# A change to a kernel

A Trainium2 kernel in raw Bass. Each change is traced through the code before it is run; then its result is given, and at the end why.

## The inputs

From the reference program:

~~~python
D_MODEL = 2048
BATCH = 1
SEQ = 256
DEPTH = 1
GRID_W = 64
CTX_LEN = 256
EPS = 1e-6
MLA_HEADS = 8
MLA_NOPE = 128
MLA_ROPE = 64
MLA_V = 128
MLA_Q_RANK = 512
MLA_KV_RANK = 512
MLA_SCALE = (MLA_NOPE + MLA_ROPE) ** -0.5
ROPE_BASE = 10000.0
NA_HEADS = 4
NA_HEAD_DIM = 128
NA_KH = 8
NA_KW = 16
NA_SCALE = NA_HEAD_DIM ** -0.5
FN_GROUPS = 4
FN_CH = 128
MLA_WIDTH = MLA_HEADS * MLA_V
NA_WIDTH = NA_HEADS * NA_HEAD_DIM
FN_WIDTH = FN_GROUPS * FN_CH
MIX_WIDTH = MLA_WIDTH + NA_WIDTH + FN_WIDTH
IN_SPLITS = (MLA_Q_RANK, MLA_KV_RANK, MLA_ROPE, NA_WIDTH, NA_WIDTH, NA_WIDTH, FN_WIDTH)
IN_COLS = sum(IN_SPLITS)
D_FF = 5632
CONV_W = 3
Q_BLOCK = 128
HEAD_DIM = 64
A_Q_HEADS = 16
A_KV_HEADS = 4
A_GROUP = A_Q_HEADS // A_KV_HEADS
WINDOW = 128
B_HEADS = 16
BLOCK = 128
D_FF_2 = ((8 * D_MODEL // 3 + 255) // 256) * 256
A_Q_W = A_Q_HEADS * HEAD_DIM
A_KV_W = A_KV_HEADS * HEAD_DIM
B_W = B_HEADS * HEAD_DIM
IN_WIDTH = sum(IN_SPLITS_2)
_drawn_inputs = setup_inputs
def setup_inputs(seed=0):
    out = dict(first_inputs(seed))
    for name, value in second_inputs(seed + 1).items():
        if name != "x":
            out[name + "_2"] = value
    return out
def setup_inputs(seed=0):
    import zlib
    import numpy as np
    out = dict(_drawn_inputs(seed))
    spreads = {}
    factors = {'g_attn': 7.577,
     'g_ffn': 3.292,
     'g_q': 8.0,
     'g_kv': 8.0,
     'na_rpb': 8.0,
     'conv_b': 4.058,
     'norm_mix_g_2': 5.144,
     'sink_logits_2': 17.777,
     'norm_ffn_g_2': 4.065,
     'norm_final_g_2': 7.653}
    for name, (base, spread) in spreads.items():
        noise = np.random.default_rng([zlib.crc32(name.encode()), seed]).standard_normal(out[name].shape)
        drawn = base * np.exp(spread * noise) if base else spread * noise
        out[name] = __import__('jax').numpy.asarray(drawn.astype(out[name].dtype))
    for name, factor in factors.items():
        out[name] = (out[name] * factor).astype(out[name].dtype)
    return out
~~~

## The kernel

This version passes the check below. Parts that the changes do not touch are left out, as marked.

~~~python
from contextlib import ExitStack
import numpy as np
import concourse.bass as bass
from concourse import mybir
F32 = mybir.dt.float32
F32R = mybir.dt.float32r
ALU = mybir.AluOpType
ACT = mybir.ActivationFunctionType
AX_X = mybir.AxisListType.X
P = 128
D = 2048
T = 256
KT = D // P
FF = 5632
FT = FF // P
R = 4
RR = 6
LEAD = R
LAG = 2
CH = 1024
GW = 512
CPG = KT // 2
EPS = 1e-6
BIG = 1e30
MLA_H, NOPE, ROPE, VD, RANK = 8, 128, 64, 128, 512
RT = RANK // P
MLA_SCALE = (NOPE + ROPE) ** -0.5
NA_H, NA_ROWS, GRID_W, NA_KH, NA_KW = 4, 4, 64, 8, 16
# ... lines 29 to 44 left out
CHUNKS = []
# ... lines 46 to 58 left out
N_CHUNKS = len(CHUNKS)
AT = {q: c for c, q in enumerate(CHUNKS)}
BASE = {s: AT[(s, 0)] for s in dict.fromkeys(q[0] for q in CHUNKS)}
# ... lines 62 to 79 left out
SEQ = []
for _c in range(N_CHUNKS):
    SEQ.append(("weights", _c))
    for _ in range(EXTRA.get(_c, 0)):
        SEQ.append(("extra", sum(q[0] == "extra" for q in SEQ)))
POS = {q: i for i, q in enumerate(SEQ)}
FIRST_EXTRA = {}
_n = 0
for _c in range(N_CHUNKS):
    FIRST_EXTRA[_c] = _n
    _n += EXTRA.get(_c, 0)
OUT_K = [0, 1, 2, 3, 6, 7, 4, 5]
TURN = 2 * CPG
SUMS = {}
N_SUMS = 0
for _s, _n in (("out", 8), ("up", 88), ("down", 16), ("qa", 8), ("kva", 2), ("qkb", 16),
# ... lines 96 to 101 stand in the diff
for _s, _n in (("kva", 2), ("vb", 4)):
    ROWS[_s] = N_ROWS
    N_ROWS += _n
NORM = {}
_t = 0
for _i, (_s, _n) in enumerate((("ffn", KT), ("fin", KT), ("mix2", KT), ("ffn2", KT), ("fin2", KT))):
    NORM[_s] = (_t, 0, _i, _n)
    _t += 0 if _s == "fin" else _n
def host_tables():
# ... lines 111 to 143 left out
    tri = (k >= q).astype(f)
    stick = np.concatenate([strict, np.zeros((P, P), f), strict, tri], axis=1)
    qi, ki = np.arange(P)[:, None], np.arange(2 * P)[None, :]
    dist = P + qi - ki
# ... lines 148 to 154 stand in the diff
            return ctx.enter_context(nc.semaphore(name))
        top = [-(-nc.sbuf_base // 32) * 32]
        def place(name, shape, dt=F32, at=None):
            size = 4 * int(np.prod(shape[1:]))
            if at is None:
                at = top[0]
                top[0] += -(-size // 32) * 32
            assert at + size <= nc.sbuf_usable_end, (name, at + size - nc.sbuf_usable_end)
            return nc.alloc_sbuf_tensor_at(name, shape, dt, offset=at), at
        K1 = 1024
        raw, _ = place("raw", [P, RR, CH])
        hi, _ = place("hi", [P, R, CH], F32R)
        lo, _ = place("lo", [P, R, CH], F32R)
        x, home = place("x", [P, KT, T])
        tmp, tmp_at = place("tmp", [P, 4, T])
        base, _ = place("base", [P, 2 * P + 2])
        ident, ones, pick = base[:, 0:P], base[:, P:2 * P], base[0:4, 2 * P:2 * P + 2]
        vecs, _ = place("vecs", [P, NV])
        cvec, _ = place("cvec", [P, 2, KT])
        csil, _ = place("csil", [P, KT, 2])
        csplit, _ = place("csplit", [P, KT, 4], F32R)
        mrows, _ = place("mrows", [P, 2, 2 * P])
        first_mod, _ = place("first_mod", [P, KT, 4])
        first_gain, _ = place("first_gain", [P, KT, 2])
        late_part, _ = place("late_part", [P, 4 * KT, 2])
        late, _ = place("late", [P, 4 * KT])
        ffn_gain, _ = place("ffn_gain", [P, KT])
        mask, _ = place("mask", [P, GRID_W])
        std, _ = place("std", [P, T])
        rinv, _ = place("rinv", [P, 2, T])
        small, _ = place("small", [P, 8 * 24])
# ... lines 186 to 188 left out
        pair, both_at = place("pair", [P, KT, 2, T], F32R)
        reg = top[0]
        assert reg + 96 * K1 <= nc.sbuf_usable_end, reg + 96 * K1 - nc.sbuf_usable_end
        both, _ = place("both", [P, KT, 2, 2, T], F32R, both_at)
        holes, _ = place("holes", [P, 2 * KT, 2, T], F32, both_at)
        xc, _ = place("xc", [P, KT, 2, T], at=reg + 32 * K1)
        kn, _ = place("kn", [P, NA_H, 2, T], at=reg + 32 * K1)
        vn, _ = place("vn", [P, 4, GW], at=reg + 40 * K1)
        cqn, _ = place("cqn", [P, RT, 2, T], F32R, reg + 48 * K1)
        qn, _ = place("qn", [P, NA_H, T], at=reg + 48 * K1)
        f_sb, _ = place("f_sb", [P, 2, GW], at=reg + 52 * K1)
        bias, _ = place("bias", [P, NA_H, 2, T], at=reg + 56 * K1)
        ckvn, _ = place("ckvn", [P, RT, 2, 2 * T], F32R, reg + 64 * K1)
        prob, _ = place("prob", [P, 2, 2, 2 * T], at=reg + 64 * K1)
        probT, _ = place("probT", [P, 2, 4, T], at=reg + 72 * K1)
        c_bc, _ = place("c_bc", [P, D], at=reg + 80 * K1)
        qnope, _ = place("qnope", [P, MLA_H, T], at=home)
        qrope, _ = place("qrope", [P, MLA_H // 2, T], at=home + 8 * K1)
        kre, _ = place("kre", [P, 2, T], at=home + 12 * K1)
        kro, _ = place("kro", [P, 2, T], at=home + 14 * K1)
        dft, _ = place("dft", [P, 4 * T + 2 * P], at=reg)
        wfn, _ = place("wfn", [P, FN_G, P], at=reg + 5 * K1)
        uv, _ = place("uv", [P, FN_G, 2 * T], at=reg + 7 * K1)
        spec, _ = place("spec", [P, FN_G, T], at=reg + 15 * K1)
        hid, _ = place("hid", [P, FT, 2, T], F32R, reg)
        sq_acc, _ = place("sq_acc", [P, 2, 2, T], at=reg + 88 * K1)
        sq_slot, _ = place("sq_slot", [P, 2, 2, T], at=reg + 92 * K1)
        gate, _ = place("gate", [P, 4, T], at=reg + 88 * K1)
        val, _ = place("val", [P, 4, T], at=reg + 92 * K1)
        qa, _ = place("qa", [P, PAIRS, T], at=reg)
        ka, _ = place("ka", [P, 2, T], at=reg + 8 * K1)
        va, _ = place("va", [P, 2, A_KV * HD], at=reg + 10 * K1)
        qkb, _ = place("qkb", [P, 2 * PAIRS, T], at=reg + 12 * K1)
        vb, _ = place("vb", [P, 2, B_H * HD], at=reg + 28 * K1)
        gates, _ = place("gates", [P, 2 * KT, T], at=reg + 36 * K1)
        W3 = 3 * P
        sa, _ = place("sa", [P, 2, 2, W3], at=reg + 68 * K1)
        saT, _ = place("saT", [P, 2, 2, W3], at=reg + 74 * K1)
        sp_, _ = place("sp_", [P, 2, 2, W3], at=reg + 80 * K1)
        zb, _ = place("zb", [P, 3, 2, W3], at=reg + 86 * K1)
# ... lines 229 to 234 stand in the diff
            o = VEC[name][0] + i
            return vecs[:, o:o + n]
        def half(bank, i):
            return ps[:, bank, i * T:(i + 1) * T]
# ... lines 239 to 247 left out
        x_again, stored = sem("x_again"), sem("stored")
        hi_ready, lo_ready, weights_used, extra_used = sem("hi_ready"), sem("lo_ready"), sem("weights_used"), sem("extra_used")
# ... lines 250 to 271 left out
        sums_ready, rows_copied, resid = sem("sums_ready"), sem("rows_copied"), sem("resid")
        sq_piece, sq_added, sq_sum, mix_ms, x_between = (sem("sq_piece"), sem("sq_added"), sem("sq_sum"), sem("mix_ms"),
                                                         sem("x_between"))
        std_ready, rinv_ready, scaled, norm_hi, norm_lo = (sem("std_ready"), sem("rinv_ready"), sem("scaled"),
# ... lines 276 to 280 left out
        m_hi, m_lo = sem("m_hi"), sem("m_lo")
        sw_scores, sw_biased, sw_max, sw_neg = sem("sw_scores"), sem("sw_biased"), sem("sw_max"), sem("sw_neg")
        sw_exps, sw_sum, sw_probs, sw_flip, sw_flipc = (sem("sw_exps"), sem("sw_sum"), sem("sw_probs"),
                                                       sem("sw_flip"), sem("sw_flipc"))
        sb_z, sb_zb, sb_ln, sb_sp, sb_suffix, sb_d, sb_a = (sem("sb_z"), sem("sb_zb"), sem("sb_ln"), sem("sb_sp"),
# ... lines 286 to 291 stand in the diff
        def split_view(part, c, k, n):
            return part[:, c % R, 0:k * n].rearrange("p (k n) -> p k n", k=k)
        def split_hi(e, a, b):
            for c in range(a, min(b, N_CHUNKS)):
                p = POS[("weights", c)]
                e.wait_ge(landed[p % RR], 16 * (p // RR + 1))
                if c >= R:
                    e.wait_ge(weights_used, c - R + 1)
                if CHUNKS[c][0] == "kr":
                    src = raw_of(p)[:, 0:CH // 2].rearrange("p (k n) -> p k n", n=ROPE)
                    dst = hi[:, c % R, :].rearrange("p (k j n) -> p k j n", j=2, n=ROPE)
                    e.activation(dst[:, :, 0], src, ACT.Copy)
                    e.activation(dst[:, :, 1], src, ACT.Copy).then_inc(hi_ready, 1)
                else:
                    e.activation(hi[:, c % R, :], raw_of(p), ACT.Copy).then_inc(hi_ready, 1)
        def split_lo(e, a, b):
            for c in range(a, min(b, N_CHUNKS)):
                p = POS[("weights", c)]
                e.wait_ge(hi_ready, c + 1)
                if CHUNKS[c][0] == "kr":
                    src = raw_of(p)[:, 0:CH // 2].rearrange("p (k n) -> p k n", n=ROPE)
                    dst = lo[:, c % R, :].rearrange("p (k j n) -> p k j n", j=2, n=ROPE)
                    top_ = hi[:, c % R, :].rearrange("p (k j n) -> p k j n", j=2, n=ROPE)
                    e.tensor_tensor(dst[:, :, 0], src, top_[:, :, 0].bitcast(F32), ALU.subtract)
                    e.tensor_tensor(dst[:, :, 1], src, top_[:, :, 1].bitcast(F32), ALU.subtract).then_inc(lo_ready, 1)
                else:
                    e.tensor_tensor(lo[:, c % R, :], raw_of(p), hi[:, c % R, :].bitcast(F32), ALU.subtract)\
                        .then_inc(lo_ready, 1)
                for i in range(FIRST_EXTRA[c], FIRST_EXTRA[c] + EXTRA.get(c, 0)):
                    late_dot(e, i)
        def late_dot(e, i):
# ... lines 323 to 326 left out
            e.tensor_tensor_reduce(out=raw_of(p), in0=raw_of(p), in1=c_bc[:, (i % 2) * CH:(i % 2 + 1) * CH], scale=1.0,
                                   scalar=0.0, op0=ALU.mult, op1=ALU.add,
                                   accum_out=late_part[:, i // 2, i % 2:i % 2 + 1]).then_inc(extra_used, 1)
        def late_bias(e, which):
            a, b = {"gt1": (0, KT), "second": (KT, 3 * KT), "gt2": (3 * KT, 4 * KT)}[which]
            n = {"gt1": 1, "second": 2, "gt2": 3}[which]
            e.wait_ge(extra_used, LATE_BY[which])
            e.tensor_tensor(late[:, a:b], late_part[:, a:b, 0], late_part[:, a:b, 1], ALU.add).then_inc(late_sum, 1)
# ... lines 335 to 342 stand in the diff
                    kt = ch * kpc + k
                    if need is not None:
                        need(kt)
                    last = jobs(kt, split_view(hi, c, kpc, w)[:, k], split_view(lo, c, kpc, w)[:, k],
                                kt == 0, kt == n_chunks * kpc - 1)
                last.then_inc(weights_used, 1)
        def features(e, bank, whi, wlo, act, first, last):
            out = ps[:, bank, :]
            both_ = act.rearrange("p s t -> p (s t)")
            if first:
                e.matmul(out, whi, both_, start=True, stop=False)
                return e.matmul(out[:, T:2 * T], wlo, act[:, 0, :], start=False, stop=False)
            e.matmul(out[:, T:2 * T], wlo, act[:, 0, :], start=False, stop=False)
            return e.matmul(out, whi, both_, start=False, stop=last)
        def three(e, out, whi, wlo, ahi, alo, first, last):
            e.matmul(out, whi, ahi, start=first, stop=False, skip_group_check=True)
            e.matmul(out, whi, alo, start=False, stop=False, skip_group_check=True)
            return e.matmul(out, wlo, ahi, start=False, stop=last, skip_group_check=True)
        def tokens(e, out, whi, wlo, ahi, alo, first, last):
            e.matmul(out, alo, whi, start=first, stop=False)
            e.matmul(out, ahi, wlo, start=False, stop=False)
# ... lines 364 to 369 stand in the diff
            e.dma_start(base[:], base_tab).then_inc(s_base, 16)
            def load(p):
                if p >= RR:
                    kind, i = SEQ[p - RR]
                    if kind == "weights":
                        e.wait_ge(lo_ready, i + 1)
# ... lines 376 to 386 left out
                load(4 + i)
            for p in range(8, 24):
                load(p)
            e.dma_start(c_bc[:], c_bc_d).then_inc(s_cbc, 16)
# ... lines 391 to 401 stand in the diff
        def square(e, n, src, scale=None):
            if n >= 2:
                e.wait_ge(sq_added, n - 1)
            if scale is None:
                e.activation(sq_slot[:, n % 2], src, ACT.Square).then_inc(sq_piece, 1)
            else:
                e.activation(sq_slot[:, n % 2, 0], src[:, 0], ACT.Square, scale=scale[:, 0:1])
                e.activation(sq_slot[:, n % 2, 1], src[:, 1], ACT.Square, scale=scale[:, 1:2]).then_inc(sq_piece, 1)
        def add_square(e, n, acc, first, apart=1):
            e.wait_ge(sq_piece, n + 1)
            if first:
                e.tensor_copy(acc, sq_slot[:, n % 2]).then_inc(sq_added, 1)
            else:
                e.wait_ge(sq_added, n + 1 - apart)
                e.tensor_tensor(acc, acc, sq_slot[:, n % 2], ALU.add).then_inc(sq_added, 1)
        def sum_squares(e, n, acc, bank):
            e.wait_ge(sq_added, n)
            for k in range(2):
                m = e.matmul(ps[:, bank, 0:T], ones, acc[:, k, :], start=(k == 0), stop=(k == 1))
            m.then_inc(sq_sum, 1)
        def root(e, name):
            idx, n = NORM[name][2], NORM[name][3]
            e.wait_ge(sq_sum, N_SUM[name])
            if idx >= 1:
                e.wait_ge(rinv_ready, idx)
            e.activation(std[:], ps[:, STAT[name], 0:T], ACT.Sqrt, bias=vec("eps"), scale=1.0 / (n * P))\
                .then_inc(std_ready, 1)
        def inv_rms(e, name, slot=0):
            idx = NORM[name][2]
            e.wait_ge(std_ready, idx + 1)
            e.reciprocal(rinv[:, slot, :], std[:]).then_inc(rinv_ready, 1)
            e.wait_ge(rinv_ready, idx + 1)
        def norm_scale(e, name, t, src, g, slot=0, out=None):
            if out is None:
                out = tmp[:, t % 4, :]
            e.scalar_tensor_tensor(out=out, in0=src, scalar=g, in1=rinv[:, slot, :], op0=ALU.mult, op1=ALU.mult)\
                .then_inc(scaled, 1)
# ... lines 439 to 477 left out
        RES = {"out": 0, "down": 16, "out2": 32, "down2": 48}
# ... lines 479 to 496 left out
        def _(e):
# ... lines 498 to 507 left out
            def first_hi(kt):
# ... lines 509 to 511 left out
                for v in range(2):
                    e.activation(t[:, v, :], t[:, v, :], ACT.Identity, bias=first_mod[:, kt, 2 + v:3 + v],
                                 scale=first_gain[:, kt, v:v + 1]).then_inc(xc_mod, 1)
# ... lines 515 to 559 left out
            for m in range(RT):
# ... lines 561 to 564 left out
                dst = sq_acc[:, 1] if m == 0 else sq_slot[:, (m - 1) % 2]
# ... lines 566 to 585 left out
            e.activation(rinv[:].rearrange("p s t -> p (s t)"), ps[:, 0, :], ACT.Sqrt, bias=vec("eps"),
                         scale=1.0 / RANK).then_inc(c_std, 1)
# ... lines 588 to 594 left out
            for r in range(NA_ROWS):
                a0 = NA_KH - 1 - r
                src = rpb[:, :, a0:a0 + NA_ROWS, :].rearrange("w h a c -> w h (a c)")
# ... lines 598 to 600 left out
            for gg in range(2):
                e.wait_ge(weights_used, BASE["ukv"] + 2 * (gg + 1))
                e.wait_ge(c_rinv, 3)
                for tt in range(4):
                    bk = ((1, 2, 3, 4), (5, 6, 7, 0))[gg][tt]
                    e.activation(holes[:, 4 * tt + 2 * gg:4 * tt + 2 * gg + 2, 1, :], by_two(ps[:, bk, :]), ACT.Copy,
                                 scale=small[:, 160 + tt:161 + tt]).then_inc(v_copied, 1)
# ... lines 608 to 610 left out
            for n in range(N + 2):
                h, t = n // 2, n % 2
                if n < N:
# ... lines 614 to 616 left out
                    src = ps[:, 3 + n % 3, :] if h < MLA_H else prob[:, h % 2, t, :]
                    e.activation(prob[:, h % 2, t, :], src, ACT.Exp, bias=small[:, 24 + n:25 + n],
                                 scale=MLA_SCALE if h < MLA_H else 1.0,
# ... lines 620 to 669 left out
            def onto_x(at, stage, size, squares_of):
                b = BASE[stage]
                end = b + 4 * size + LEAD
                e.preload_act_table_set("sqrt_and_others")
                for g in range(4):
                    to = min(b + (g + 1) * size + LEAD + CPG, end - 1)
                    split_hi(e, at, to)
                    at = max(at, to)
                    squares_of(g)
                split_hi(e, end - 1, end)
            def resid_squares(stage, n):
                def squares_of(g):
                    for i in range(2):
                        e.wait_ge(resid, RES[stage] + 4 * g + 2 * i + 2)
                        square(e, n + 2 * g + i, x[:, 4 * g + 2 * i:4 * g + 2 * i + 2, :])
                return squares_of
# ... lines 686 to 695 left out
            def ffn(s_up, s_down, n_ffn, conv):
                def turn(j):
                    b = BASE[s_up] + TURN * j
                    u = SUMS[s_up] + 8 * j
                    def centre_tap(group_, buf, m):
                        f = FT * group_ + m + 4 * j
                        e.activation(buf[:, m, :], tmp[:, m, :], ACT.Identity, bias=vec("conv_b", f),
                                     scale=vec("conv_w", 2 * FT + f)).then_inc(centre, 1)
                    def hidden(m):
# ... lines 705 to 759 left out
            for i in range(PAIRS + 2):
# ... lines 761 to 766 left out
                if i < PAIRS:
                    e.wait_ge(sw_neg, 2 * (i + 1))
                    e.activation(small[:, 128:132], small[:, 132:136], ACT.Exp).then_inc(sw_exps, 1)
                    for h in range(2):
                        for b_ in range(2):
                            q = slice(0, P) if b_ == 0 else slice(P, W3)
                            k = 2 * h + b_
                            e.activation(sa[:, i % 2, h, q], sa[:, i % 2, h, q], ACT.Exp,
                                         bias=small[:, 136 + k:137 + k],
                                         accum_out=small[:, 140 + k:141 + k]).then_inc(sw_exps, 1)
                hi_of(2)
                if i < PAIRS:
# ... lines 779 to 783 left out
                    e.activation(lnb[:], lnb[:], ACT.Exp, scale=-1.0).then_inc(sb_step, 1)
                    e.wait_ge(sb_step, 2 * i + 2)
                    e.activation(lnb[:], lnb[:], ACT.Ln, bias=1.0).then_inc(sb_ln, 1)
                hi_of(3)
                if 1 <= i <= PAIRS:
# ... lines 789 to 792 left out
                    e.activation(saT[:, n % 2], ps[:, 4:6, 0:W3], ACT.Copy).then_inc(sw_flipc, 1)
# ... lines 794 to 806 left out
                if i < PAIRS:
                    e.wait_ge(weights_used, BASE["gates"] + (i + 1) * CPG)
                    for q in range(2):
                        e.activation(gates[:, 4 * i + 2 * q:4 * i + 2 * q + 2, :].rearrange("p a t -> p (a t)"),
                                     ps[:, 2 * (i % 2) + q, :], ACT.Copy).then_inc(gates_raw, 1)
                for t in O2_AT.get(i, ()):
                    e.wait_ge(o2_raw, 2 * (t % 4) + 2)
                    e.activation(pair[:, 2 * t:2 * t + 2, 0, :], qkb[:, 2 * t:2 * t + 2, :], ACT.Copy).then_inc(o2_hi, 1)
# ... lines 815 to 818 left out
            for g in range(4):
                b = BASE["bra"] + g * 4 + LEAD
                open_gates(g)
                split_hi(e, b, b + 4)
            for g in range(4):
                b = BASE["brb"] + g * 4 + LEAD
                open_gates(4 + g)
                split_hi(e, b, b + 4)
                for m in range(4):
                    t = 4 * g + m
                    e.wait_ge(merged, t + 1)
                    e.activation(pair2[:, t, 0, :], gates[:, t, :], ACT.Copy).then_inc(m_hi, 1)
            onto_x(BASE["out2"] + LEAD, "out2", CPG, resid_squares("out2", SQ["ffn2"]))
# ... lines 832 to 839 stand in the diff
            e.tensor_tensor(csplit[:, :, 2:4], csil[:], csplit[:, :, 0:2].bitcast(F32), ALU.subtract)\
                .then_inc(csplit_lo, 1)
            split_lo(e, 0, 4)
            def modulation(kt):
                e.wait_ge(mod_turned, kt + 1)
                e.tensor_tensor(first_mod[:, kt], ps[:, 7, 0:4], vec("b_first", 4 * kt, 4), ALU.add).then_inc(mod_ready, 1)
                e.wait_ge(mod_ready, kt + 1)
                e.scalar_tensor_tensor(out=first_gain[:, kt], in0=first_mod[:, kt, 0:2], scalar=1.0,
                                       in1=vec("g_attn", kt).to_broadcast([P, 2]), op0=ALU.add, op1=ALU.mult)\
# ... lines 849 to 853 left out
            for i in range(4):
                split_lo(e, 4 + i, 5 + i)
                for kt in range(4 * i, 4 * i + 4):
                    e.wait_ge(sqx_piece, kt + 1)
                    if kt == 0:
                        e.tensor_copy(sq_acc[:, 0], sq_slot[:, 0]).then_inc(sqx_added, 1)
                    else:
                        e.wait_ge(sqx_added, kt)
                        e.tensor_tensor(sq_acc[:, 0], sq_acc[:, 0], sq_slot[:, kt % 2], ALU.add).then_inc(sqx_added, 1)
# ... lines 863 to 867 left out
            e.reciprocal(rinv[:], rinv[:]).then_inc(rinvx, 1)
# ... lines 869 to 885 left out
            for m in range(RT):
                e.wait_ge(cq_hi, m + 1 if m % 2 else m + 2)
                e.scalar_tensor_tensor(out=cqn[:, m, 1, :], in0=half(m // 2, m % 2), scalar=vec("g_q", m),
                                       in1=cqn[:, m, 0, :].bitcast(F32), op0=ALU.mult, op1=ALU.subtract).then_inc(cq_lo, 1)
# ... lines 890 to 914 left out
            for g in range(6):
                if g < 4:
                    e.wait_ge(weights_used, BASE["uqn"] + g + 1)
                    dst = qnope[:, 2 * g:2 * g + 2, :]
                else:
                    e.wait_ge(weights_used, BASE["uqr"] + 2)
                    dst = qrope[:, 2 * (g - 4):2 * (g - 4) + 2, :]
# ... lines 922 to 945 left out
            for n in range(N + 2):
                h, t = n // 2, n % 2
                if n < N:
# ... lines 949 to 964 left out
                    e.tensor_scalar(small[:, 24 + n:25 + n], small[:, n:n + 1],
                                    -(MLA_SCALE if h < MLA_H else 1.0), None, ALU.mult).then_inc(negmax, 1)
# ... lines 967 to 980 left out
                if n < N:
                    e.wait_ge(exps, n + 1)
                    e.reciprocal(small[:, 72 + n:73 + n], small[:, 48 + n:49 + n]).then_inc(recips, 1)
                    e.wait_ge(recips, n + 1)
                    pb = prob[:, h % 2, t, :]
                    e.tensor_scalar(pb, pb, small[:, 72 + n:73 + n], None, ALU.mult).then_inc(probs, 1)
# ... lines 987 to 1004 left out
            def sum_out(bank, out):
                e.tensor_reduce(out, ps[:, bank, :].rearrange("p (s t) -> p t s", s=2), AX_X, ALU.add)\
                    .then_inc(sums_ready, 1)
            def add_onto_x(t, src, gt):
                g = 1.0 if gt is None else late[:, gt + t:gt + t + 1]
                e.scalar_tensor_tensor(out=x[:, t, :], in0=src, scalar=g, in1=x[:, t, :], op0=ALU.mult, op1=ALU.add)\
                    .then_inc(resid, 1)
            def residual(stage, n, t, m, gt):
                e.wait_ge(sums_ready, SUMS[stage] + n + 1)
                add_onto_x(t, tmp[:, m, :], gt)
            def squared(name):
                def add(g):
# ... lines 1017 to 1025 stand in the diff
                    e.wait_ge(weights_used, b + (g + 1) * size)
                    for m in range(4):
                        if g:
                            e.wait_ge(resid, RES[stage] + 4 * (g - 1) + m + 1)
                        sum_out(4 * (g % 2) + m, tmp[:, m, :])
                        if m:
                            residual(stage, 4 * g + m - 1, 4 * g + m - 1, m - 1, gt)
                        split_lo(e, at, min(at + 2, end - 1))
# ... lines 1034 to 1040 stand in the diff
                split_lo(e, at, to)
                at = max(at, to)
                e.wait_ge(weights_used, b + (g + 1) * CPG)
                if g == 0:
                    e.wait_ge(x_again, 16)
                for m in range(4):
                    if g in (0, 3):
                        add_onto_x(4 * g + m, half((1 if g == 0 else 3) + m // 2, m % 2), GT1)
                    else:
                        if g == 2:
                            e.wait_ge(resid, 4 + m + 1)
                        sum_out(((3, 4, 5, 6), (7, 0, 1, 2))[g - 1][m], tmp[:, m, :])
# ... lines 1053 to 1059 left out
                if g == 2:
                    late_bias(e, "second")
                    e.scalar_tensor_tensor(out=ffn_gain[:], in0=late[:, SC2:SC2 + KT], scalar=1.0,
                                           in1=vec("g_ffn", 0, KT), op0=ALU.add, op1=ALU.mult).then_inc(late_gain, 1)
# ... lines 1064 to 1068 left out
            def ffn(s_up, s_down, n_ffn, conv, gt, then):
                def turn(j):
                    b = BASE[s_up] + TURN * j
                    u = SUMS[s_up] + 8 * j
                    def taps(group_, buf, m):
                        f = FT * group_ + m + 4 * j
                        e.wait_ge(centre, 4 * group_ + m + 1 + 8 * j)
                        e.scalar_tensor_tensor(out=buf[:, m, 1:T], in0=tmp[:, m, 0:T - 1], scalar=vec("conv_w", f),
                                               in1=buf[:, m, 1:T], op0=ALU.mult, op1=ALU.add).then_inc(sides, 1)
# ... lines 1078 to 1081 left out
                    def product(m):
# ... lines 1083 to 1086 left out
                        else:
                            e.wait_ge(sums_ready, u + 4 + m + 1)
                        e.tensor_tensor(val[:, m, :], val[:, m, :] if conv else tmp[:, m, :], gate[:, m, :],
                                        ALU.mult).then_inc(prod, 1)
                    def hidden_low(m):
                        e.wait_ge(hid_hi, 44 * n_ffn + m + 1 + 4 * j)
# ... lines 1093 to 1095 left out
                    e.wait_ge(weights_used, b + CPG)
# ... lines 1097 to 1105 left out
                    e.wait_ge(weights_used, b + 2 * CPG)
                    for m in range(4):
                        if not conv:
                            e.wait_ge(silu_done, 44 * n_ffn + m + 1 + 4 * j)
                        sum_out(4 + m, tmp[:, m, :])
# ... lines 1111 to 1114 left out
                        c = b + LEAD + 2 * CPG + 2 * m
                        split_lo(e, c, c + 2)
                    product(3)
                    for m in (1, 2, 3):
                        hidden_low(m)
                for j in range(11):
# ... lines 1121 to 1127 stand in the diff
            ffn("up", "down", 0, True, GT2, squared_twice)
            inv_rms(e, "fin")
            e.tensor_tensor(rinv[:, 1, :], rinv[:, 0, :], rinv[:, 0, :], ALU.mult).then_inc(mix_ms, 1)
            e.wait_ge(mix_ms, 1)
            e.wait_ge(sq_sum, 3)
            e.scalar_tensor_tensor(out=rinv[:, 1, :], in0=ps[:, STAT["mix2"], 0:T], scalar=1.0 / D, in1=rinv[:, 1, :],
                                   op0=ALU.mult, op1=ALU.mult).then_inc(mix_ms, 1)
            def block1_out(t):
                e.scalar_tensor_tensor(out=x[:, t, :], in0=x[:, t, :], scalar=vec("g_final", t), in1=rinv[:, 0, :],
                                       op0=ALU.mult, op1=ALU.mult).then_inc(x_between, 1)
# ... lines 1138 to 1151 left out
            for g in range(2):
# ... lines 1153 to 1155 left out
                e.wait_ge(weights_used, BASE["qa"] + (g + 1) * CPG)
# ... lines 1157 to 1162 left out
            e.wait_ge(weights_used, BASE["kva"] + CPG)
# ... lines 1164 to 1166 left out
            for g in range(4):
                split_lo(e, b + LEAD + g * CPG, b + LEAD + (g + 1) * CPG)
                e.wait_ge(weights_used, b + (g + 1) * CPG)
# ... lines 1170 to 1176 left out
            for i in range(PAIRS + 2):
# ... lines 1178 to 1213 left out
                if i < PAIRS:
# ... lines 1215 to 1219 left out
                    for h in range(2):
                        for b_ in range(2):
                            q = slice(0, P) if b_ == 0 else slice(P, W3)
                            k = 2 * h + b_
                            e.tensor_scalar(sa[:, i % 2, h, q], sa[:, i % 2, h, q], small[:, 152 + k:153 + k], None,
                                            ALU.mult).then_inc(sw_probs, 1)
# ... lines 1226 to 1244 left out
            for br, stage in enumerate(("bra", "brb")):
                for g in range(4):
                    b = BASE[stage] + g * 4
                    split_lo(e, b + LEAD, b + LEAD + 4)
                    e.wait_ge(weights_used, b + 4)
# ... lines 1250 to 1253 left out
                    for m in range(4):
                        t = 16 * br + 4 * g + m
                        e.wait_ge(sums_ready, SUMS[stage] + 4 * g + m + 1)
                        e.wait_ge(gate_open, 4 * br + g + 1)
                        e.tensor_tensor(gates[:, t, :], gates[:, t, :], tmp[:, m, :], ALU.mult).then_inc(gated, 1)
# ... lines 1259 to 1267 left out
                                e.wait_ge(m_hi, t + 1)
                                e.tensor_tensor(pair2[:, t, 1, :], gates[:, t, :], pair2[:, t, 0, :].bitcast(F32),
                                                ALU.subtract).then_inc(m_lo, 1)
            onto_x(BASE["out2"] + LEAD, "out2", CPG, None, BASE["up2"] + LEAD, squared("ffn2"))
# ... lines 1272 to 1280 stand in the diff
            e.wait_ge(csplit_lo, 1)
            def mod_half(kt, h):
                for i in (2 * h, 2 * h + 1):
                    c = AT[("mod", 4 * kt + i)]
                    e.wait_ge(lo_ready, c + 1)
# ... lines 1286 to 1288 left out
                    for k in range(4):
                        q = csplit[:, 4 * i + k, :]
                        e.matmul(out, q, split_view(hi, c, 4, 2 * P)[:, k], start=(i == 0 and k == 0), stop=False)
                        m = e.matmul(out, q, split_view(lo, c, 4, 2 * P)[:, k], start=False, stop=(i == 3 and k == 3))
                    m.then_inc(weights_used, 1)
# ... lines 1294 to 1307 left out
            def first(kt):
                c = AT[("a", kt)]
                e.wait_ge(lo_ready, c + 1)
# ... lines 1311 to 1318 left out
                r.then_inc(weights_used, 1)
            def rotary(i):
                c = AT[("kr", i)]
                e.wait_ge(lo_ready, c + 1)
# ... lines 1323 to 1326 left out
                r.then_inc(weights_used, 1)
# ... lines 1328 to 1573 left out
            def wide(banks, act, n=4):
                def jobs(kt, whi, wlo, first_, last):
# ... lines 1576 to 1589 left out
            e.wait_ge(resid, 4)
            group(e, BASE["out"] + 2 * CPG, CPG, 2, GW, wide((7, 0, 1, 2), po))
            e.wait_ge(sums_ready, SUMS["out"] + 2)
# ... lines 1593 to 1598 left out
            group(e, BASE["out"] + 3 * CPG, CPG, 2, GW, last_out)
            sum_squares(e, 8, sq_acc[:, 0], STAT["ffn"])
            def ffn(s_up, s_down, n_ffn, name, stat_no):
                e.wait_ge(std_ready, stat_no)
                for j in range(11):
                    for g in range(2):
                        e.wait_ge(sums_ready, SUMS[s_up] - 4 + 4 * g + 8 * j)
                        group(e, BASE[s_up] + (2 * j + g) * CPG, CPG, 2, GW, wide(range(4 * g, 4 * g + 4), px),
                              need=normed(name) if j == 0 and g == 0 else None)
                def hidden(kt):
                    e.wait_ge(hid_lo, 44 * n_ffn + kt + 1)
# ... lines 1610 to 1618 stand in the diff
            for g in range(2):
                group(e, BASE["qa"] + g * CPG, CPG, 2, GW, wide(range(4 * g, 4 * g + 4), px),
                      need=None if g else normed("mix2"))
            e.wait_ge(sums_ready, SUMS["qa"] + 4)
            def kva_jobs(kt, whi, wlo, first_, last):
                for m in range(2):
                    features(e, m, whi[:, m * P:(m + 1) * P], wlo[:, m * P:(m + 1) * P], px(kt), first_, last)
                for tt in range(2):
                    r = tokens(e, ps[:, 2 + tt, 0:T], whi[:, T:2 * T], wlo[:, T:2 * T], px(kt)[:, 0, tok(tt)],
                               px(kt)[:, 1, tok(tt)], first_, last)
                return r
            group(e, BASE["kva"], CPG, 2, GW, kva_jobs)
            e.wait_ge(sums_ready, SUMS["qa"] + 8)
            for g in range(4):
                if g == 1:
                    e.wait_ge(rows_copied, ROWS["kva"] + 2)
                e.wait_ge(sums_ready, SUMS["qkb"] - 4 + 4 * g)
                b = 4 - 4 * (g % 2)
                group(e, BASE["qkb"] + g * CPG, CPG, 2, GW, wide(range(b, b + 4), px))
            e.wait_ge(sums_ready, SUMS["qkb"] + 12)
# ... lines 1639 to 1645 left out
            e.wait_ge(sums_ready, SUMS["qkb"] + 16)
# ... lines 1647 to 1650 left out
            def bra_chunk(c):
                jobs = wide((0, 1, 2, 3), px)
                e.wait_ge(lo_ready, BASE["bra"] + c + 1)
                e.wait_ge(o2_lo, c + 1)
                for k in range(2):
                    kt = 2 * c + k
                    last = jobs(kt, split_view(hi, BASE["bra"] + c, 2, GW)[:, k],
                                split_view(lo, BASE["bra"] + c, 2, GW)[:, k], kt == 0, kt == PAIRS - 1)
                last.then_inc(weights_used, 1)
            def gate_chunks(g, a, b):
# ... lines 1661 to 1664 left out
                for ch in range(a, b):
                    c = BASE["gates"] + g * CPG + ch
                    e.wait_ge(lo_ready, c + 1)
                    for k in range(2):
                        kt = 2 * ch + k
                        whi, wlo = split_view(hi, c, 2, GW)[:, k], split_view(lo, c, 2, GW)[:, k]
                        for m in range(4):
                            out = ps[:, 2 * (g % 2) + m // 2, (m % 2) * T:(m % 2 + 1) * T]
                            w = slice(m * P, (m + 1) * P)
                            e.matmul(out, whi[:, w], pair[:, kt, 0, :], start=(kt == 0 and m % 2 == 0), stop=False,
                                     skip_group_check=True)
                            e.matmul(out, whi[:, w], pair[:, kt, 1, :], start=False, stop=False,
                                     skip_group_check=True)
                            last = e.matmul(out, wlo[:, w], pair[:, kt, 0, :], start=False, stop=(kt == KT - 1),
                                            skip_group_check=True)
# ... lines 1680 to 1733 left out
            def mix(n):
# ... lines 1735 to 1737 left out
                for br in range(2):
# ... lines 1739 to 1742 left out
                    c0 = slice(br * T, br * T + P)
# ... lines 1744 to 1778 left out
            for br, stage in enumerate(("bra", "brb")):
                for g in range(0 if br else 1, 4):
                    if br or g >= 2:
                        e.wait_ge(sums_ready, SUMS[stage] + 4 * (g - 1))
# ... lines 1783 to 1786 left out
                    group(e, BASE[stage] + 4 * g, 4, 2, GW, wide(range(b, b + 4), lambda kt: pair[:, 8 * br + kt]),
                          need=split_mix)
            e.wait_ge(sums_ready, SUMS["brb"] + 12)
            for g in range(4):
                e.wait_ge(sums_ready, SUMS["out2"] - 4 + 4 * g)
                b = 4 * (g % 2)
                group(e, BASE["out2"] + g * CPG, CPG, 2, GW, wide(range(b, b + 4), lambda kt: pair2[:, kt]),
# ... lines 1794 to 1800 stand in the diff
    wide = np.zeros(rpb.shape[:2] + (2 * GRID_W - 1,), rpb.dtype)
    o = GRID_W - NA_KW
    wide[:, :, o:o + 2 * NA_KW - 1] = rpb
    return np.stack([wide[:, :, GRID_W - 1 - w:2 * GRID_W - 1 - w] for w in range(GRID_W)])
def lay_stream(g):
    w_mod, w_in, w_uq, w_ukv = g["w_mod"][0], g["w_in"][0], g["w_uq"][0], g["w_ukv"][0]
    w_up, w_down, w_in2, w_up2, w_down2 = g["w_up"][0], g["w_down"][0], g["w_in_2"][0], g["w_ffn_in_2"][0], g["w_ffn_down_2"][0]
    modT = np.ascontiguousarray(w_mod[:, 2 * D:].T)
# ... lines 1809 to 1812 left out
    def plain(w, i, per, col0=0):
        g_, ch = i // per, i % per
# ... lines 1815 to 1817 left out
    for p, (kind, i) in enumerate(SEQ):
# ... lines 1819 to 1840 left out
        elif s == "out":
            g_, ch = i // CPG, OUT_K[i % CPG]
            out[p] = rows(g["w_out"][0], 2 * ch, 2, (g_ * GW, (g_ + 1) * GW))
        elif s in ("up", "up2"):
            g_, ch = i // CPG, i % CPG
# ... lines 1846 to 1891 left out
def kernel(**inputs):
    import concourse.bacc as bacc
    from concourse.bass_utils import run_bass_kernel_spmd
    arrays = lay_out(inputs)
    nc = bacc.Bacc("TRN2", target_bir_lowering=False, num_devices=1, dynamic_dma_scratch_size=4096)
    maps, args = {}, []
    for name in _ORDER:
# ... lines 1899 to 1905 stand in the diff
~~~

## The check

Each version is built for the chip and then run in the instruction-level simulator with its race detector on. The run must end, and the outputs must be finite and agree with the reference within bounds. A version can fail by a data race, a semaphore race, a deadlock, NaN or inf, wrong values, a read of memory that it has not written, or a refusal by the build. The simulator fills memory that was never written with NaN and refuses most reads of bytes that still belong to an earlier tile. The race detector takes semaphore waits and drains, with what follows from them, as order. Queue order serves between TensorE's matmuls and transposes, except in the row-tile case below; on another engine it does not order a compute instruction's write after an earlier compute instruction's read, whatever the distance. It also counts as data races, when nothing orders them, two engines on one PSUM bank and 32-partition quadrant, reads included; two matmuls from different row tiles of one tiling mode into one bank and quadrant; and two Pool instructions in which different Q7 cores both read or both write the same 16 partitions, the cores being counted from each operand's start partition. A wait on an engine's compute instruction covers its earlier compute instructions. Most reads of SBUF or PSUM bytes last written under another tensor's name are refused, padding included.

## Change 1, to the kernel above

~~~diff
--- before.py
+++ after.py
@@ -96,6 +96,7 @@
                ("bra", 16), ("brb", 16), ("out2", 16), ("up2", 88), ("down2", 16)):
     SUMS[_s] = N_SUMS
     N_SUMS += _n
+TAIL = [(0, 0), (0, 1), (1, 0), (2, 0), (2, 1), (1, 1), (3, 0), (3, 1)]
 O2_AT = {7: (0, 1), 8: (2,), 9: (3, 4, 5, 6, 7)}
 ROWS = {}
 N_ROWS = 0
@@ -148,7 +149,7 @@
     dist = np.where((dist >= 0) & (dist < P), dist, BIG).astype(f)
     return dict(base_tab=base, rope_tab=rope, dft_tab=dft, na_mask=na_mask, stick_tab=stick, dist_tab=dist)
 def two_blocks(nc, stream, cvec_d, c_bc_d, vecs_d, xc_d, x_d, rpb, w_fnet, base_tab, rope_tab, dft_tab, na_mask,
-               stick_tab, dist_tab, outT):
+               stick_tab, dist_tab, out_d):
     ctx = ExitStack()
     with ctx:
         def sem(name):
@@ -229,6 +230,8 @@
         lnb, _ = place("lnb", [P, 2, W3], at=tmp_at)
         dist, _ = place("dist", [P, 2 * P], at=reg + 95 * K1)
         stick, _ = place("stick", [P, 4 * P], at=rope_at)
+        xg, _ = place("xg", [P, KT, T], at=both_at)
+        out_sb, _ = place("out_sb", [P, 2, D], at=both_at + 16 * K1)
         pair2, _ = place("pair2", [P, KT, 2, T], F32R, reg)
         ps = ctx.enter_context(nc.psum_tensor("ps", [P, 8, 512], F32))
         def vec(name, i=0, n=1):
@@ -286,6 +289,9 @@
                                                            sem("sb_suffix"), sem("sb_d"), sem("sb_a"))
         sb_step = sem("sb_step")
         mixed2, o2_raw, o2_hi, o2_lo = sem("mixed2"), sem("o2_raw"), sem("o2_hi"), sem("o2_lo")
+        column_done, last_square, final_gain = sem("column_done"), sem("last_square"), sem("final_gain")
+        tok_sum, tok_std, tok_rinv, tok_turned = sem("tok_sum"), sem("tok_std"), sem("tok_rinv"), sem("tok_turned")
+        out_act, out_dve = sem("out_act"), sem("out_dve")
         block = ctx.enter_context(nc.Block())
         def raw_of(p):
             return raw[:, p % RR, :]
@@ -335,8 +341,8 @@
             e.wait_ge(late_sum, n)
             e.tensor_tensor(late[:, a:b], late[:, a:b], vec("b_late", a, b - a), ALU.add).then_inc(late_mod, 1)
             e.wait_ge(late_mod, n)
-        def group(e, c0, n_chunks, kpc, w, jobs, need=None):
-            for ch in range(n_chunks):
+        def group(e, c0, n_chunks, kpc, w, jobs, need=None, left=0):
+            for ch in range(n_chunks - left):
                 c = c0 + ch
                 e.wait_ge(lo_ready, c + 1)
                 for k in range(kpc):
@@ -364,6 +370,18 @@
             return e.matmul(out, ahi, whi, start=False, stop=last)
         def tok(tt):
             return slice(tt * P, (tt + 1) * P)
+        def by_column(e, c, banks, act, kt0):
+            e.wait_ge(lo_ready, c + 2)
+            for m in range(4):
+                for k in range(4):
+                    ch = c + k // 2
+                    r = features(e, banks[m], split_view(hi, ch, 2, GW)[:, k % 2, tok(m)],
+                                 split_view(lo, ch, 2, GW)[:, k % 2, tok(m)], act(kt0 + k), False, k == 3)
+                    if m == 3 and k == 1:
+                        r.then_inc(weights_used, 1)
+                r.then_inc(column_done if m < 3 else weights_used, 1)
+        def to_tokens(q, tt):
+            return ps[:, 2 * q + tt, :], out_sb[:, tt, q * GW:(q + 1) * GW]
         @block.sync
         def _(e):
             e.dma_start(cvec[:], cvec_d).then_inc(s_c, 16)
@@ -391,11 +409,10 @@
             e.dma_start(rope[:], rope_tab).then_inc(s_rope, 16)
             for p in range(24, len(SEQ)):
                 load(p)
-            ov = outT.rearrange("(t p) n -> p t n", p=P)
-            for i in range(4):
-                e.wait_ge(scaled, NORM["fin2"][0] + 4 * (i + 1))
-                e.dma_start(ov[:, 4 * i:4 * i + 4, :], x[:, 4 * i:4 * i + 4, :]).then_inc(stored, 16)
-            e.wait_ge(stored, 64)
+            for n, (q, tt) in enumerate(TAIL):
+                e.wait_ge(out_dve if n % 2 else out_act, n // 2 + 1)
+                e.dma_start(out_d[tt * P:(tt + 1) * P, q * GW:(q + 1) * GW], to_tokens(q, tt)[1]).then_inc(stored, 16)
+            e.wait_ge(stored, 128)
         STAT = {"ffn": 0, "fin": 0, "mix2": 1, "ffn2": 0, "fin2": 0}
         SQ = {"ffn": 0, "fin": 8, "ffn2": 24, "fin2": 32}
         N_SUM = {"ffn": 1, "fin": 2, "ffn2": 4, "fin2": 5}
@@ -832,8 +849,29 @@
             root(e, "ffn2")
             norm_hi_part(e, "ffn2")
             ffn("up2", "down2", 1, False)
-            onto_x(BASE["down2"] + LEAD + CPG, "down2", FT // 2, resid_squares("down2", SQ["fin2"]))
-            root(e, "fin2")
+            def final_tiles(g):
+                for i in range(2):
+                    t = 4 * g + 2 * i
+                    if t < KT - 2:
+                        e.wait_ge(resid, RES["down2"] + t + 2)
+                        square(e, SQ["fin2"] + 2 * g + i, x[:, t:t + 2, :])
+                    for a in range(2):
+                        if t == KT - 2:
+                            e.wait_ge(resid, RES["down2"] + t + a + 1)
+                            if a == 0:
+                                e.wait_ge(sq_added, SQ["fin2"] + 6)
+                            e.activation(sq_slot[:, 1, a], x[:, t + a, :], ACT.Square).then_inc(last_square, 1)
+                        e.activation(xg[:, t + a, :], x[:, t + a, :], ACT.Copy, scale=vec("g_final2", t + a))\
+                            .then_inc(final_gain, 1)
+            onto_x(BASE["down2"] + LEAD + CPG, "down2", FT // 2, final_tiles)
+            e.wait_ge(tok_sum, 1)
+            e.activation(small[:, 0:2], ps[:, 3, 0:2], ACT.Sqrt, bias=vec("eps"), scale=1.0 / D).then_inc(tok_std, 1)
+            e.wait_ge(tok_rinv, 1)
+            for n in range(0, 8, 2):
+                q, tt = TAIL[n]
+                src, dst = to_tokens(q, tt)
+                e.wait_ge(tok_turned, n + 1)
+                e.activation(dst, src, ACT.Copy, scale=small[:, 2 + tt:3 + tt]).then_inc(out_act, 1)
         @block.vector
         def _(e):
             e.wait_ge(csplit_hi, 1)
@@ -1017,9 +1055,9 @@
                     for i in range(2):
                         add_square(e, SQ[name] + 2 * g + i, sq_acc[:, 0], g == 0 and i == 0)
                 return add
-            def onto_x(at, stage, size, gt, end, squared_):
+            def onto_x(at, stage, size, gt, end, squared_, groups=4):
                 b = BASE[stage]
-                for g in range(4):
+                for g in range(groups):
                     to = min(b + (g + 1) * size + LEAD, end - 1)
                     split_lo(e, at, to)
                     at = max(at, to)
@@ -1034,7 +1072,7 @@
                         at = min(at + 2, end - 1)
                     residual(stage, 4 * g + 3, 4 * g + 3, 3, gt)
                     squared_(g)
-                split_lo(e, end - 1, end)
+                split_lo(e, at, end)
             b, end = BASE["out"], BASE["up"] + LEAD
             for g in range(4):
                 to = min(b + (g + 1) * CPG + LEAD, end - 1)
@@ -1121,7 +1159,8 @@
                     turn(j)
                 if conv:
                     late_bias(e, "gt2")
-                onto_x(BASE[s_down] + LEAD + CPG, s_down, FT // 2, gt, BASE[s_down] + 4 * (FT // 2) + LEAD, then)
+                onto_x(BASE[s_down] + LEAD + CPG, s_down, FT // 2, gt, BASE[s_down] + 4 * (FT // 2) + LEAD, then,
+                       4 if conv else 3)
             def squared_twice(g):
                 for i in range(4):
                     add_square(e, SQ["fin"] + 4 * g + i, sq_acc[:, i % 2], g == 0 and i < 2, 2)
@@ -1272,9 +1311,24 @@
             inv_rms(e, "ffn2")
             norm_apply(e, "ffn2", lambda t: vec("g_ffn2", t))
             ffn("up2", "down2", 1, False, None, squared("fin2"))
-            inv_rms(e, "fin2")
-            for t in range(KT):
-                norm_scale(e, "fin2", t, x[:, t, :], vec("g_final2", t), out=x[:, t, :])
+            for m in range(4):
+                if m < 3:
+                    e.wait_ge(column_done, m + 1)
+                else:
+                    e.wait_ge(weights_used, N_CHUNKS)
+                e.wait_ge(resid, RES["down2"] + 8 + m + 1)
+                sum_out(4 + m, tmp[:, m, :])
+                residual("down2", 12 + m, 12 + m, m, None)
+                if m == 2:
+                    add_square(e, SQ["fin2"] + 6, sq_acc[:, 0], False)
+            e.wait_ge(tok_std, 1)
+            e.reciprocal(small[:, 2:4], small[:, 0:2]).then_inc(tok_rinv, 1)
+            e.wait_ge(tok_rinv, 1)
+            for n in range(1, 8, 2):
+                q, tt = TAIL[n]
+                src, dst = to_tokens(q, tt)
+                e.wait_ge(tok_turned, n + 1)
+                e.tensor_scalar(dst, src, small[:, 2 + tt:3 + tt], None, ALU.mult).then_inc(out_dve, 1)
         @block.tensor
         def _(e):
             e.wait_ge(s_base, 16)
@@ -1610,9 +1664,13 @@
                 for g in range(4):
                     e.wait_ge(sums_ready, SUMS[s_down] - 4 + 4 * g)
                     b = 4 * (g % 2)
+                    last = g == 3 and n_ffn
                     group(e, BASE[s_down] + g * FT // 2, FT // 2, 2, GW, wide(range(b, b + 4), lambda kt: hid[:, kt]),
-                          need=hidden if g == 0 else None)
-                e.wait_ge(sums_ready, SUMS[s_down] + 16)
+                          need=hidden if g == 0 else None, left=2 if last else 0)
+                    if last:
+                        by_column(e, N_CHUNKS - 2, range(4, 8), lambda kt: hid[:, kt], FT - 4)
+                if not n_ffn:
+                    e.wait_ge(sums_ready, SUMS[s_down] + 16)
             ffn("up", "down", 0, "ffn", NORM["ffn"][2] + 1)
             sum_squares(e, 24, sq_acc[:, 0], STAT["fin"])
             sum_squares(e, 24, sq_acc[:, 1], STAT["mix2"])
@@ -1794,7 +1852,33 @@
                       need=None if g else lambda kt: e.wait_ge(m_lo, kt + 1))
             sum_squares(e, 32, sq_acc[:, 0], STAT["ffn2"])
             ffn("up2", "down2", 1, "ffn2", NORM["ffn2"][2] + 1)
-            sum_squares(e, 40, sq_acc[:, 0], STAT["fin2"])
+            def tok_squares(sq, first, last):
+                for tt in range(2):
+                    m = e.matmul(ps[:, 3, tt:tt + 1], sq[:, tok(tt)], ones[:, 0:1], start=first and tt == 0, stop=last,
+                                 skip_group_check=True)
+                return m
+            def turn_out(n):
+                q, tt = TAIL[n]
+                e.wait_ge(final_gain, 4 * q + 4)
+                if q >= 2:
+                    e.wait_ge(sums_ready, SUMS["down2"] + 8 + 2 * q + tt + 1)
+                for i in range(4):
+                    m = e.transpose(ps[:, 2 * q + tt, i * P:(i + 1) * P], xg[:, 4 * q + i, tok(tt)], ident)
+                m.then_inc(tok_turned, 1)
+            e.wait_ge(sq_added, SQ["fin2"] + 7)
+            for k in range(2):
+                tok_squares(sq_acc[:, 0, k], k == 0, False)
+            e.wait_ge(last_square, 1)
+            tok_squares(sq_slot[:, 1, 0], False, False)
+            turn_out(0)
+            turn_out(1)
+            e.wait_ge(last_square, 2)
+            tok_squares(sq_slot[:, 1, 1], False, True).then_inc(tok_sum, 1)
+            for n in (2, 3, 4):
+                turn_out(n)
+            e.wait_ge(tok_std, 1)
+            for n in (5, 6, 7):
+                turn_out(n)
 _ORDER = ("stream", "cvec", "c_bc", "vecs", "xc", "x", "rpb", "w_fnet", "base_tab", "rope_tab", "dft_tab", "na_mask",
           "stick_tab", "dist_tab")
 def toeplitz(rpb):
@@ -1899,7 +1983,7 @@
         a = np.ascontiguousarray(arrays[name])
         maps[f"in_{name}"] = a
         args.append(nc.dram_tensor(f"in_{name}", a.shape, mybir.dt.from_np(a.dtype), kind="ExternalInput").ap())
-    args.append(nc.dram_tensor("outT", (D, T), F32, kind="ExternalOutput").ap())
+    args.append(nc.dram_tensor("out", (T, D), F32, kind="ExternalOutput").ap())
     two_blocks(nc, *args)
     r = run_bass_kernel_spmd(nc, [maps], core_ids=[0])
-    return np.ascontiguousarray(r.results[0]["outT"].T)[None]
+    return r.results[0]["out"][None]
~~~

### Trace

1. The diff in order.
- `TAIL`: eight (q, tt) pairs. `outT` becomes `out_d`.
- `xg` (16 KiB at `both_at`) and `out_sb` (16 KiB at `both_at + 16 * K1`): both alias `pair`.
- Nine new semaphores.
- `group` gains `left`; `by_column` and `to_tokens` are new.
- sync: eight stores of [128, 512] replace four.
- ACT: `final_tiles`, a [P, 2] Sqrt into `small[:, 0:2]`, four scaled copies.
- DVE: `onto_x` gains `groups`, and its closing `split_lo` starts at `at`. The last four sums become a tail, followed by a reciprocal and four scaled copies.
- PE: the last two chunks go column by column; token sums go to bank 3; 32 transposes fill banks 0-7.
- Output is (T, D).

2. Space and names. `pair` is 16·2·256·4 = 32 KiB, exactly `xg` plus `out_sb`, so `hid` at `reg` is untouched. `xg[:, t + a, :]` is written for all t from 0 to 15, and each `out_sb` block by one copy. Could PE still read `pair` when `xg` is first written? That write follows `resid` from down2's group 0, which follows `weights_used` for its 22 chunks. PE issued the up2 matmuls earlier, so the wait covers them. `out_sb` is written later still.

3. `onto_x` on DVE. With groups=4 and end = b+4·size+4, g=3 leaves at = end-1, so `split_lo(e, at, end)` equals the old call. For out2 the end is written `BASE["up2"] + LEAD`, the same value if up2 follows directly; `CHUNKS` is left out. With groups=3 and size 22, g=2 reaches b+70, then four steps of 2 give b+78. The closing call runs to N_CHUNKS (clamped). Does this leave ACT and DVE waiting on each other? ACT splits to b+78 before `final_tiles(2)`, which needs the `resid` increments of g=2. DVE issues the last of those after lo chunks up to b+78, so it finishes them. ACT then splits the rest as `weights_used` allows. PE's group 3 starts at `sums_ready` SUMS+8, already given by g=1.

4. `by_column`. `left=2` runs 20 chunks, kt 0..39; `FT - 4` = 40 and k = 0..3 give 40..43. Chunk c + k//2, row k%2, columns `tok(m)` match the (2, GW) view. The group leaves its sums unstopped, and k==3 stops each bank. `lo_ready >= c+2` covers both chunks; R=4 slots hold them, since the last hi split needs only `weights_used` N-4, below the N-2 already reached. Increments: m=3, k=1 gives N-1, when every read of chunk N-2 has been issued; the end gives N. The code places down2 as the last stage through `N_CHUNKS - 2`; the list itself is not printed.

5. DVE tail. m=0..2 wait `column_done` m+1; m=3 waits N_CHUNKS. While DVE reads bank 4+m for m=0..2, PE's column sums write bank 5+m or later, and at m=3 they are finished, so there is no bank clash with them. `tmp[:, m]` is reused after `resid` RES+8+m+1, the add from group 2. `residual("down2", 12+m, ...)` waits SUMS+13+m, the sum just issued.

6. Squares. SQ is 32. Groups 0-2 make pieces 32..37. For g=3, t=12 makes piece 38 in slot 0, after `resid` +14 and `sq_added` 37. DVE adds it at m=2, having already issued the +13, +14 and +15 residuals, so no cycle. For t=14, ACT waits +15 and `sq_added` 38, meaning piece 37 has left slot 1. It writes slot 1 half 0, then after +16 half 1. `add_square(38)` brings `sq_added` to 39 = SQ+7, which PE awaits. Two halves of `sq_acc` plus two slot halves cover all 16 tiles once.

7. Token sums in bank 3. Is bank 3 free? Its last reader is DVE's g=2, m=3 sum, before the add that PE awaited. `start=first and tt == 0` is true only on the first matmul. By the Trainium skill's PSUM page it clears the bank's written bits, so column 1 finds its bit clear and overwrites; later matmuls add in both columns. The intervening `turn_out(0)` and `turn_out(1)` use banks 0 and 1, so they do not clear bank 3's bits. Shapes: stationary [128, 128], moving `ones[:, 0:1]`, output [128, 1], all F32. ACT reads after `tok_sum`, which covers PE's earlier matmuls.

8. Transposes. Pair (q, tt) uses bank 2q+tt. Bank 3 is (1, 1), at n=5, after `e.wait_ge(tok_std, 1)`, so the Sqrt's read is complete. Banks 0-2 had their g=2 sums read before the awaited `sq_added`. For q=2, tt=0 the wait is SUMS+13, bank 4's sum; then +14, +15 and +16 for banks 5, 6 and 7. `final_gain` 4q+4 counts the q block's four tiles, issued in t order. Each tile becomes [tokens, 128 features] at column i·128, matching `out_sb[:, tt, q*512...]`.

9. Could the tail hang? PE reaches `tok_sum` after `last_square` 2 and the eight transposes of `turn_out(0)` and `turn_out(1)`, needing `final_gain` 4. ACT needs `tok_sum`, gives `tok_std`; DVE answers `tok_rinv`; ACT continues. PE's n=2..4 need `final_gain` 8 and 12 and sums +13, +14, all past. The final q=3 pairs need 16, issued by ACT before it waits on `tok_sum`. Nothing closes a loop.

10. Operand legality and `small`. A Copy with a [P, 1] scale on PSUM already occurs in the v copies; Sqrt keeps its bias form. Outputs are SBUF F32. `small[:, 0:2]` and `[:, 2:4]` last served attention, ordered long before through `resid`. DVE's reciprocal reads after `tok_std`, and its scalar use follows its own wait on `tok_rinv`, which answers the stale-scalar warning on the VectorE page.

11. Stores. Even n waits `out_act` n//2+1, odd n `out_dve` n//2+1, each from one engine in order. Eight stores make 128. The removed `root("fin2")`, `inv_rms` and `scaled` steps had no later waiter left: the old store loop is removed too. The removed SUMS+16 wait guarded the old bank-0 sum; steps 7 and 8 replace it. Semaphore total: nine more, but the full count is partly left out and cannot be formed.

12. Values. x·g is transposed, then scaled per token by 1/sqrt(mean + eps), the same norm by a different order; `scale=1.0 / D` fits the 2048-wide sum.

13. Forecast: no fault found. The riskiest access is the transpose into bank 3 over the token sums, closed by `e.wait_ge(tok_std, 1)` before n=5. What remains uncertain is the unseen chunk list and the semaphore total. The version should pass.

Verdict before the run: it passes the check (chance of passing: 87 in 100).

### Result

The version passed the check. It also gave the right result on a Trainium2 chip.

## Why change 1 passed

A near version deadlocked:

~~~text
DeadlockException: Deadlock detected!
simulate(): machine quiescent with 41 timeline(s) still parked — deadlock:
  core 0 I-10975: parked on SemWait { wait: SyncWait { sync_type: semaphore, id: 238, ant_name: Some("column_done"), wait_mode: sem_ge_imm, wait_value: Some(1), wait_reg: None }, receive_overhead_ns: 11 }
  core 0 I-2144: parked on SemWait { wait: SyncWait { sync_type: semaphore, id: 119, ant_name: Some("lo_ready"), wait_mode: sem_ge_imm, wait_value: Some(879), wait_reg: None }, receive_overhead_ns: 0 }
[cut]
~~~

From that version to this one:

~~~diff
--- before.py
+++ after.py
@@ -1073,5 +1073,5 @@
                     residual(stage, 4 * g + 3, 4 * g + 3, 3, gt)
                     squared_(g)
-                split_lo(e, max(at, end - 1), end)
+                split_lo(e, at, end)
             b, end = BASE["out"], BASE["up"] + LEAD
             for g in range(4):
~~~

The easiest place to break is the `lo` supply for the last column group. DVE now calls `onto_x` with `groups` 3 for "down2". Starting at b+12 (b is `BASE["down2"]`), its pieces end at b+34, b+56 and b+78. `end` is b+92, while `split_lo` stops at `min(b, N_CHUNKS)`, b+88 if down2 is last in the unprinted list. Chunks b+78 to b+87 are therefore left for the closing call, and `split_lo(e, at, end)` makes them.

The near version closed with `split_lo(e, max(at, end - 1), end)`, which starts at b+91, past the last chunk, and does nothing. `lo_ready` then stays at b+78. The message shows a wait for `lo_ready` 879, the count that the split of chunk b+78 would bring; that makes b 800. It does not name the engine: PE's `e.wait_ge(lo_ready, c + 1)` with c = b+78 needs this count, and so does sync's `e.wait_ge(lo_ready, i + 1)` in `load`, which the number I-2144, far below the I-10975 of DVE's wait, fits better, since the code writes sync's block before DVE's and PE's after it. The wait on `column_done` 1 fits DVE's tail at m=0: DVE waits for PE, and PE waits for a chunk DVE will never split.

In the kernel before the change, four groups brought `at` to `end - 1`, so the old closing call skipped nothing.

The deciding rule comes from the code: the closing split must start where the last group stopped. The other new risk, the transpose into bank 3 over the token sums, is held by `e.wait_ge(tok_std, 1)` before n=5.

The trace in hindsight. The forecast was right. Step 3 decided it: it counted `at` as b+78 after three groups and had the closing call run on to N_CHUNKS, the very line whose near form deadlocks. Step 4's claim that down2 is last and step 3's that up2 follows out2 lean on the left-out chunk list; the pass and the `column_done` wait in the message, which DVE reached past its closing call, agree with the first. The doubt in step 11 about the semaphore total is settled, since the build and the run passed.

To carry over. When a loop that also feeds a shared stream is cut short, recount where its progress index stops, and check that the closing call starts there and not at an end marker that may lie past the clamp.
